# A change to a kernel

A Trainium2 kernel in raw Bass. Each change is traced through the code before it is run; then its result is given, and at the end why.

## The inputs

From the reference program:

~~~python
D_MODEL = 1024
BATCH = 1
SEQ = 1024
DEPTH = 1
RET_HEADS = 4
RET_HEAD_DIM = D_MODEL // 2 // RET_HEADS
RET_WIDTH = RET_HEADS * RET_HEAD_DIM
RET_CHUNK = 128
DN_HEADS = 4
DN_HEAD_DIM = D_MODEL // 2 // DN_HEADS
DN_WIDTH = DN_HEADS * DN_HEAD_DIM
DN_CHUNK = 64
CONV_WIDTH = 4
ROPE_THETA = 10000.0
N_GROUPS = 4
EXPERTS_PER_GROUP = 8
N_EXPERTS = N_GROUPS * EXPERTS_PER_GROUP
TOP_K = 2
D_EXPERT = D_MODEL // 2
N_MOD = 6
NORM_EPS = 1e-6
IN_COLS = 4 * RET_WIDTH + 4 * DN_WIDTH + 2 * DN_HEADS
GRID_W = 64
NA_HEAD_DIM = 64
NA_WIDTH = D_MODEL // 2
NA_HEADS = NA_WIDTH // NA_HEAD_DIM
NA_KH = 8
NA_KW = 16
GLA_HEADS = 4
GLA_VAL_WIDTH = D_MODEL - NA_WIDTH
GLA_DV = GLA_VAL_WIDTH // GLA_HEADS
GLA_DK = GLA_DV // 2
GLA_KEY_WIDTH = GLA_HEADS * GLA_DK
GLA_GATE_RANK = 16
GLA_GATE_NORM = 16.0
GLA_CHUNK = 64
D_MIX = NA_WIDTH + GLA_VAL_WIDTH
D_FF = 4 * D_MODEL
D_IN = sum(IN_SPLITS)
EPS = 1e-6
_drawn_inputs = setup_inputs
def setup_inputs(seed=0):
    out = dict(first_inputs(seed))
    for name, value in second_inputs(seed + 1).items():
        if name != "x":
            out[name + "_2"] = value
    return out
def setup_inputs(seed=0):
    import zlib
    import numpy as np
    out = dict(_drawn_inputs(seed))
    spreads = {}
    factors = {'dn_norm_w': 3.976,
     'norm2_w': 2.831,
     'b_group': 3.707,
     'b_expert': 5.624,
     'final_norm_w': 4.217,
     'ln_mix_g_2': 3.141,
     'na_rpb_2': 143.125,
     'gla_gate_bias_fwd_2': 4.309,
     'gla_gate_bias_bwd_2': 4.503,
     'gla_norm_g_2': 20.675,
     'ln_ff_g_2': 10.845,
     'ln_final_g_2': 21.625}
    for name, (base, spread) in spreads.items():
        noise = np.random.default_rng([zlib.crc32(name.encode()), seed]).standard_normal(out[name].shape)
        drawn = base * np.exp(spread * noise) if base else spread * noise
        out[name] = __import__('jax').numpy.asarray(drawn.astype(out[name].dtype))
    for name, factor in factors.items():
        out[name] = (out[name] * factor).astype(out[name].dtype)
    return out
~~~

## The kernel

This version passes the check below. Parts that the changes do not touch are left out, as marked.

~~~python
from contextlib import ExitStack, contextmanager
import numpy as np
import concourse.bass as bass
from concourse import mybir
F32 = mybir.dt.float32
I32 = mybir.dt.int32
U32 = mybir.dt.uint32
ALU = mybir.AluOpType
ACT = mybir.ActivationFunctionType
AX = mybir.AxisListType
ds = bass.ds
P = 128
T = 1024
D = 1024
NT = T // P
NK = D // P
BANK = 512
NEG = -1.0e30
EPS = 1e-6
RH = 4
DH = 128
RC = 128
DC = 64
GROUPS, PER_GROUP = 4, 8
NE = GROUPS * PER_GROUP
DE = D // 2
BLOCKS = 2 * T // P + NE
ROWS, W = 16, 64
KH, KW = 8, 16
NAH, NAD = 8, 64
DK, DV = 64, 128
DFF = 4 * D
NF = DFF // P
IN1 = 8 * 512 + 8
IN2 = 3 * 512 + 2 * 256 + 2 * 512 + 32
LEVELS = (1, 2, 4, 8, 16, 32)
def shape_constants():
# ... lines 38 to 47 left out
    c["chunk"] = same
    c["before"] = j < i[None, :]
    for b in LEVELS:
        c[f"level{b}"] = (i[None, :] // (2 * b) == j // (2 * b)) & (i[None, :] % (2 * b) >= b) & (j % (2 * b) < b)
# ... lines 52 to 58 left out
    c["token"] = j + P * np.arange(NT)[None, :]
    c["steps"] = np.repeat(P * np.arange(NT)[None, :], P, 0)
    c["inv_freq"] = np.repeat((np.float32(10000.0) ** (-np.arange(0, DH, 2, dtype=np.float32) / np.float32(DH)))[None, :], P, 0)
    q = i % W
# ... lines 63 to 67 left out
class Line:
    def __init__(self, k, name, step=1, credit=0, engine=None):
        self.k, self.step, self.count, self.engine = k, step, credit, engine
        self.sem = k.ctx.enter_context(k.nc.semaphore(name))
        self.name = name
        k.lines.append(self)
    def __call__(self, instruction):
        instruction.then_inc(self.sem, self.step)
        self.count += self.step
        loop = self.k.loop
        assert loop is None or self in loop.per, f"{self.name} is not among the loop's lines"
        return Mark(self, self.count, loop)
class Mark:
    def __init__(self, line, at, loop, ago=0):
        self.line, self.at, self.loop, self.ago = line, at, loop, ago
    def before(self, rounds):
        return Mark(self.line, self.at, self.loop, self.ago + rounds)
    def order(self):
        back = self.ago * self.loop.per[self.line] * self.line.step if self.loop else 0
        return (self.at - back) if self.loop is None or not self.loop.over else self.value()
    def value(self):
        if self.loop is None:
            return self.at
        per = self.loop.per[self.line] * self.line.step
        if self.loop.over:
            return self.at + (self.loop.n - 1) * per
        return self.loop.i * per + (self.at - self.ago * per)
class Rounds:
    def __init__(self, k, n, per):
        self.k, self.n, self.per, self.over = k, n, dict(per), False
    def __enter__(self):
        assert self.k.loop is None
        self.k.loop = self
        self.base = {line: line.count for line in self.per}
        self.fori = self.k.nc.Fori(0, self.n)
        self.i = self.fori.__enter__()
        return self
    def last(self, line, ago=1):
        return Mark(line, self.base[line] + self.per[line] * line.step, self, ago)
    def step(self, line, nth, ago=1):
        return Mark(line, self.base[line] + nth * line.step, self, ago)
    def __exit__(self, *failed):
        self.fori.__exit__(*failed)
        if failed[0] is None:
            made = {line: (line.count - self.base[line]) // line.step for line in self.per}
            assert made == self.per, "steps a round: " + ", ".join(f"{x.name} {n}" for x, n in made.items())
            for line, per in self.per.items():
                line.count = self.base[line] + self.n * per * line.step
            self.over = True
            self.k.loop = None
class Program:
    CREDIT = 256
    def __init__(self, nc, ctx, io, tap=None):
        self.nc, self.ctx, self.io, self.lines, self.loop, self.areas = nc, ctx, io, [], None, 0
        self.tap = tap
        self.v = Line(self, "vector_steps", credit=self.CREDIT, engine=nc.vector)
        self.a = Line(self, "scalar_steps", credit=self.CREDIT, engine=nc.scalar)
        self.p = Line(self, "tensor_steps", credit=self.CREDIT, engine=nc.tensor)
        self.g = Line(self, "gpsimd_steps", credit=self.CREDIT, engine=nc.gpsimd)
        for line in (self.v, self.a, self.p, self.g):
            line.engine.sem_inc(line.sem, self.CREDIT)
        self.slot = [Line(self, f"load_slot{n}", step=16) for n in range(10)]
        self.soft = [Line(self, f"soft_slot{n}", step=16) for n in range(5)]
        self.store = Line(self, "stores", step=16)
        self.passed = ctx.enter_context(nc.semaphore("waits_passed"))
    def area(self, shape, dtype=F32):
        self.areas += 1
        return self.nc.sbuf_tensor(f"area{self.areas}", list(shape), dtype)
    def wait(self, engine, *marks):
        latest = {}
        for m in marks:
            if m.line not in latest or m.order() > latest[m.line].order():
                latest[m.line] = m
        for m in latest.values():
            engine.wait_ge(m.line.sem, m.value())
    @contextmanager
    def only(self, engine, cond, line, steps):
        before = self.now(line)
        with engine.If(cond):
            yield
        assert line.count == before[0].at + steps * line.step
        with engine.Else():
            self.wait(engine, *before)
            engine.sem_inc(line.sem, steps * line.step)
    def settled(self, engine):
        engine.sem_inc(self.passed, 1)
    def now(self, *lines):
        return [Mark(x, x.count, self.loop) for x in lines]
    def meet(self):
        assert self.loop is None
        for engine in (self.nc.sync, self.nc.vector, self.nc.scalar, self.nc.tensor, self.nc.gpsimd):
            for line in self.lines:
                if line.count:
                    engine.wait_ge(line.sem, line.count)
    def rounds(self, n, **per):
        return Rounds(self, n, {self.named(k): c for k, c in per.items() if c})
    def named(self, k):
        lines = {"v": self.v, "a": self.a, "p": self.p, "g": self.g, "store": self.store}
        lines.update({f"s{n}": x for n, x in enumerate(self.slot)})
        lines.update({f"q{n}": x for n, x in enumerate(self.soft)})
        return lines[k]
    def take(self, line, after, chain):
        own = self.now(line) if chain else [m for m in after if m.line is line]
        self.wait(line.engine, *own, *[m for m in after if m.line is not line])
    def V(self, instruction, *args, after=(), chain=True, **kw):
        self.take(self.v, after, chain)
        return self.v(instruction(*args, **kw))
    def A(self, out, in_, func, after=(), chain=True, **kw):
        self.take(self.a, after, chain)
        return self.a(self.nc.scalar.activation(out, in_, func, **kw))
    def G(self, instruction, *args, after=(), **kw):
        self.take(self.g, after, True)
        return self.g(instruction(*args, **kw))
def wide(ap, axis, n):
    shape = list(ap.shape)
    shape.insert(axis, n)
    return ap.unsqueeze(axis).broadcast_to(shape)
def interleave(*streams):
    streams = list(streams)
    while streams:
        streams = [x for x in streams if next(x, x) is not x]
def spread(dram, n, parts=P):
    return bass.AP(dram.tensor, dram.offset, [[0, parts], [1, n]])
def rstd(k, out, total, n, m, eps=EPS):
    v = k.nc.vector
    m = k.V(v.tensor_scalar, out, total, 1.0 / n, eps, ALU.mult, ALU.add, after=[m])
    m = k.V(v.reciprocal, out, out, after=[m])
    return k.A(out, out, ACT.Sqrt, after=[m])
def norm_transpose(k, x, xT, scale, shift, xn_dram=None):
    nc = k.nc
    with ExitStack() as c:
        sq = c.enter_context(k.area([P, D], F32))
        xn = c.enter_context(k.area([P, D], F32))
        ss = c.enter_context(k.area([P, 2], F32))
        store = 1 if xn_dram is not None else 0
        with k.rounds(NT, a=2 + NK // 2, v=3 + NK // 2, p=2, q4=store) as r:
            i = r.i
            m = k.A(sq[:, :], x[:, ds(i, 1), :].squeeze(1), ACT.Square, accum_out=ss[:, 0:1], after=[r.step(k.v, 2)])
            m = rstd(k, ss[:, 1:2], ss[:, 0:1], D, m)
            before = [r.last(k.p)] + ([r.last(k.soft[4])] if store else [])
            m = k.V(nc.vector.tensor_scalar, xn[:, :], x[:, ds(i, 1), :].squeeze(1), ss[:, 1:2], None, ALU.mult,
                    after=[m] + before)
            if store:
                k.wait(nc.gpsimd, m)
                k.soft[4](nc.gpsimd.dma_start(xn_dram[ds(i * P, P), :], xn[:, :]))
            for half in range(2):
                bank = k.bank[half]
# ... lines 215 to 219 left out
                for q in range(4):
# ... lines 221 to 223 left out
                    if half == 0:
                        k.A(dst, src, ACT.Identity, scale=scale[:, f:f + 1],
                            bias=shift[:, f:f + 1] if shift is not None else 0.0, after=[t])
                    elif shift is not None:
                        k.V(nc.vector.tensor_scalar, dst, src, scale[:, f:f + 1], shift[:, f:f + 1],
                            ALU.mult, ALU.add, after=[t])
                    else:
                        k.V(nc.vector.tensor_scalar, dst, src, scale[:, f:f + 1], None, ALU.mult, after=[t])
    k.meet()
def load_columns(k, slot, wbuf, w, col, n, after=()):
    k.wait(k.nc.sync, *after)
    return k.slot[slot](k.nc.sync.dma_start(wbuf, w[:, ds(col, n)].rearrange("(k p) c -> p k c", p=P)))
def project(k, xT, w, col0, chunks, evacuate, v=0, a=0, g=0):
    nc = k.nc
    with ExitStack() as c:
        wbuf = [c.enter_context(k.area([P, NK, BANK], F32)) for _ in range(2)]
        def chunk(s, at, before, used):
            loaded = load_columns(k, s, wbuf[s][:, :, :], w, at * BANK + col0, BANK, after=used)
            for m in range(NT):
                k.wait(nc.tensor, *before(m))
                if m == 0:
                    k.wait(nc.tensor, loaded)
                for f in range(NK):
                    t = nc.tensor.matmul(k.bank[m][:, :], xT[:, f, m * P:(m + 1) * P], wbuf[s][:, f, :],
                                         start=f == 0, stop=f == NK - 1)
                evacuate(at, m, k.bank[m], k.p(t))
        if chunks % 2 == 0 and chunks > 2:
            with k.rounds(chunks // 2, p=2 * NT, v=2 * v, a=2 * a, g=2 * g, s0=1, s1=1) as r:
                chunk(0, r.i * 2, lambda m: [r.last(k.v), r.last(k.a)], [r.step(k.p, NT)])
                made = k.now(k.v, k.a)
                chunk(1, r.i * 2 + 1, lambda m: made, [r.last(k.p)])
        else:
            for n in range(chunks):
                made = k.now(k.v, k.a)
                chunk(n % 2, n, lambda m: made, k.now(k.p) if n > 1 else [])
    k.meet()
def modulation(k, mod, gates):
    nc, io = k.nc, k.io
    third = 2 * D
    with ExitStack() as c:
# ... lines 264 to 271 left out
        k.wait(nc.vector, bias, silu)
        with k.rounds(NK // 2, v=6, s0=1, s1=1, s2=1, s3=1, s4=1, s5=1) as r:
            for h in range(2):
                for j in range(3):
                    s = 3 * h + j
                    k.wait(nc.sync, r.step(k.v, s + 1))
                    m = k.slot[s](nc.sync.dma_start(wa[s][:, :], io["w_ada"][ds((r.i * 2 + h) * P, P), j * third:(j + 1) * third]))
                    part = acc[:, j * third:(j + 1) * third]
                    k.V(nc.vector.scalar_tensor_tensor, part, wa[s][:, :], cT[:, ds(r.i * 2 + h, 1)], part, ALU.mult, ALU.add,
                        after=[m, r.step(k.v, s - 2, ago=0) if h else r.step(k.v, s + 4)])
        done = k.now(k.v)
        k.wait(nc.tensor, *done)
        for j in range(6 * NK):
            t = nc.tensor.matmul(k.bank[0][:, j:j + 1], acc[:, j * P:(j + 1) * P], k.c("ones")[:, 0:1], start=True, stop=True)
        t = k.p(t)
        k.V(nc.vector.tensor_copy, mod[:, :], k.bank[0][:, 0:6 * NK], after=[t])
        for n, (gate, at) in enumerate(((gates[0], 2), (gates[1], 5))):
            for h in range(2):
                b = 1 + 2 * n + h
                t = k.p(nc.tensor.matmul(k.bank[b][:, :], k.c("ones"), acc[:, at * D + h * BANK:at * D + (h + 1) * BANK],
                                         start=True, stop=True))
                k.V(nc.vector.tensor_copy, gate[:, h * BANK:(h + 1) * BANK], k.bank[b][:, :], after=[t])
# ... lines 294 to 324 left out
def heads_norm(k, o, sq, ss, weight, gate, n, m, gate_mark):
    v = k.nc.vector
    h = o.shape[1]
    m = k.V(v.tensor_tensor, sq, o, o, ALU.mult, after=[m])
    m = k.V(v.tensor_reduce, ss, sq, AX.X, ALU.add, after=[m])
    m = rstd(k, ss, ss, n, m)
    m = k.V(v.tensor_tensor, o, o, wide(ss, 2, n), ALU.mult, after=[m])
    if weight is not None:
        m = k.V(v.tensor_tensor, o, o, wide(weight, 1, h), ALU.mult, after=[m])
    return k.V(v.tensor_tensor, o, o, gate, ALU.mult, after=[m, gate_mark])
def transposes(k, bank, src, n=4, after=()):
    nc = k.nc
    k.wait(nc.tensor, *after)
    for h in range(n):
        t = nc.tensor.transpose(bank[:, h * P:(h + 1) * P], src[:, h * P:(h + 1) * P], k.c("ident"))
    return k.p(t)
def retention(k, hT, mixT, cos, sin):
    nc, io = k.nc, k.io
    v = nc.vector
    with ExitStack() as c:
        sb = lambda *s: c.enter_context(k.area(list(s), F32))
        qkvg = sb(P, NT, 4 * BANK)
        def evacuate(chunk, m, bank, mark):
            dst = qkvg[:, m, ds(chunk * BANK, BANK)]
            if m % 2:
                k.V(v.tensor_copy, dst, bank[:, :], after=[mark])
            else:
                k.A(dst, bank[:, :], ACT.Copy, after=[mark])
        project(k, hT, io["w_in"], 0, 4, evacuate, v=4, a=4)
        qk, qkT, kw, t1, sT = sb(P, 2 * BANK), sb(P, 2 * BANK), sb(P, BANK), sb(P, 2 * BANK), sb(P, BANK)
# ... lines 355 to 358 left out
        gamma = [1.0 - 2.0 ** (-5.0 - h) for h in range(RH)]
        with k.rounds(NT, v=17, a=5, g=3, p=5) as r:
            i = r.i
            row = qkvg[:, ds(i, 1), :].squeeze(1)
# ... lines 363 to 421 left out
def delta(k, hT, mixT):
# ... lines 423 to 425 left out
    with ExitStack() as c:
# ... lines 427 to 430 left out
        def keep_z(chunk, m, bank, mark):
            k.A(z[:, m, :], bank[:, :], ACT.Silu, after=[mark])
# ... lines 433 to 444 left out
        with ExitStack() as c2:
# ... lines 446 to 450 left out
            for s in range(2):
                k.V(v.memset, raw[s][:, 0:3], 0.0, after=[m])
            k.wait(nc.scalar, *k.now(k.v))
            def use(r, j, s, banks, mark):
                m = k.A(raw[s][:, 3:3 + BANK], banks[0][:, :], ACT.Copy, after=[mark, r.last(k.v)])
# ... lines 456 to 501 left out
        qT, kT, kbT, qgT, eg, dec, B, at = (sb(P, BANK) for _ in range(8))
# ... lines 503 to 507 left out
        with k.rounds(NT, v=44, a=18, g=5, p=24) as r:
# ... lines 509 to 544 left out
            mB = k.V(v.tensor_tensor, B[:, :], k.bank[4][:, :], dec[:, :], ALU.mult, after=[t, md])
            mat = k.V(v.tensor_tensor, at[:, :], k.bank[5][:, :], dec[:, :], ALU.mult)
            mm = k.V(v.tensor_tensor, hd(BM[:, :]), hd(B[:, :]), wide(k.c("level1"), 1, RH), ALU.mult, after=[mB])
            mu = k.V(v.scalar_tensor_tensor, hd(U[:, :]), hd(BM[:, :]), -1.0, wide(k.c("ident"), 1, RH), ALU.mult, ALU.add, after=[mm])
            t = transposes(k, k.bank[6], BM[:, :], after=[mm])
            mx = k.V(v.scalar_tensor_tensor, hd(X[:, :]), hd(k.bank[6][:, :]), -1.0, wide(k.c("ident"), 1, RH), ALU.mult, ALU.add, after=[t])
            for b in LEVELS[1:]:
# ... lines 552 to 557 left out
                t = k.p(t)
                my = k.A(Y[:, :], k.bank[7][:, :], ACT.Copy, after=[t])
                k.wait(nc.tensor, my)
                for h in range(RH):
# ... lines 562 to 573 left out
            t = k.p(t)
            mw = k.A(nw[:, :], k.bank[7][:, :], ACT.Copy, scale=-1.0, after=[t])
            k.wait(nc.tensor, mw, mqg, mat)
            for q in range(2):
# ... lines 578 to 583 left out
                t = k.p(t)
                mv = k.A(vn[rows, :], k.bank[0][rows, :], ACT.Copy, after=[t])
                k.wait(nc.tensor, mv)
                for h in range(RH):
# ... lines 588 to 591 left out
                for h in range(RH):
                    s = slice(h * P, (h + 1) * P)
                    cs = slice(h * P + q * DC, h * P + (q + 1) * DC)
                    nc.tensor.matmul(k.bank[4][rows, s], qgT[:, cs], state[:, s], start=True, stop=False)
                    to = nc.tensor.matmul(k.bank[4][rows, s], at[rows, cs], vn[rows, s], start=False, stop=True)
                to = k.p(to)
                for h in range(RH):
                    s = slice(h * P, (h + 1) * P)
                    ms = k.V(v.scalar_tensor_tensor, state[:, s], state[:, s], gtot[:, q, ds(i, 1), h:h + 1].squeeze(1),
                             k.bank[1 + q][:, s], ALU.mult, ALU.add, after=[t, to] if h == 0 else [])
                k.wait(nc.tensor, ms)
            m = k.V(v.tensor_copy, o[:, :], k.bank[4][:, :], after=[to])
            m = heads_norm(k, hd(o[:, :]), hd(sq[:, :]), ss[:, :], dnw[:, :], hd(col(z, i)), DH, m, to)
            t = transposes(k, k.bank[5], o[:, :], after=[m])
            k.A(mixT[:, 4:6, ds(i * P, P)], k.bank[5][:, 0:2 * P].rearrange("p (h t) -> p h t", h=2), ACT.Copy, after=[t])
            k.A(mixT[:, 6:8, ds(i * P, P)], k.bank[5][:, 2 * P:].rearrange("p (h t) -> p h t", h=2), ACT.Copy)
    k.meet()
def residual(k, mixT, w, x, gate):
# ... lines 610 to 613 left out
        def add(chunk, m, bank, mark):
            dst = x[:, m, chunk * BANK:(chunk + 1) * BANK]
            if gate is None:
                k.V(nc.vector.tensor_tensor, dst, dst, bank[:, :], ALU.add, after=[mark])
                return
            t = tmp[m % 2]
            a = k.V(nc.vector.tensor_tensor, t[:, :], bank[:, :], gate[:, chunk * BANK:(chunk + 1) * BANK], ALU.mult,
                    after=[mark] + pending[m % 2])
            pending[m % 2] = [k.G(nc.gpsimd.tensor_tensor, dst, dst, t[:, :], ALU.add, after=[a])]
        project(k, mixT, w, 0, 2, add)
def route(k, h2T, gates, where, tokens, experts):
    nc, io = k.nc, k.io
    v = nc.vector
    NL = GROUPS + NE
    with ExitStack() as c:
        sb = lambda *s, dt=F32: c.enter_context(k.area(list(s), dt))
        wr, br = sb(P, NK, NL), sb(P, NL)
        lg, eq = sb(P, NT, NL), sb(P, NT, NE)
        gp, top, ix, ixf = sb(P, NT, 8), sb(P, NT, 8), sb(P, NT, 8, dt=U32), sb(P, NT, 8)
        sel = sb(P, NT, PER_GROUP)
        hot = sb(P, 2, NT, NE)
# ... lines 635 to 646 left out
        m = k.V(v.tensor_tensor, lg[:, :, :], k.bank[0][:, 0:NT * NL].rearrange("p (m e) -> p m e", m=NT),
                wide(br[:, :], 1, NT), ALU.add, after=[t, loaded])
        m1 = k.V(v.memset, gp[:, :, :], NEG)
        m = k.V(v.tensor_copy, gp[:, :, 0:GROUPS], lg[:, :, 0:GROUPS], after=[m, m1])
        for n in range(NT):
            mt = k.V(v.max, top[:, n, :], gp[:, n, :], after=[m])
            mi = k.V(v.max_index, ix[:, n, :], top[:, n, :], gp[:, n, :], after=[mt])
        m = k.V(v.tensor_copy, ixf[:, :, 0:1], ix[:, :, 0:1], after=[mi])
        m2 = k.V(v.tensor_tensor, gp[:, :, 0:GROUPS], gp[:, :, 0:GROUPS], top[:, :, 0:1].broadcast_to([P, NT, GROUPS]), ALU.subtract, after=[mi])
        m2 = k.A(gp[:, :, 0:GROUPS], gp[:, :, 0:GROUPS], ACT.Exp, after=[m2])
        mz = k.V(v.tensor_reduce, a1[:, :], gp[:, :, 0:GROUPS], AX.X, ALU.add, after=[m2])
        me = k.V(v.tensor_tensor, eq[:, :, 0:GROUPS], wide(k.c("row")[:, 0:GROUPS], 1, NT), ixf[:, :, 0:1].broadcast_to([P, NT, GROUPS]), ALU.is_equal, after=[m])
        for n in range(GROUPS):
            src = lg[:, :, GROUPS + n * PER_GROUP:GROUPS + (n + 1) * PER_GROUP]
            pick = eq[:, :, n:n + 1].broadcast_to([P, NT, PER_GROUP])
            if n == 0:
                ms = k.V(v.tensor_tensor, sel[:, :, :], src, pick, ALU.mult, after=[me])
            else:
                mp = k.V(v.tensor_tensor, both[:, :, 0:PER_GROUP], src, pick, ALU.mult, after=[ms])
                ms = k.V(v.tensor_tensor, sel[:, :, :], sel[:, :, :], both[:, :, 0:PER_GROUP], ALU.add, after=[mp])
# ... lines 667 to 681 left out
        for n in range(NT):
            for q in range(n + 1):
                t = nc.tensor.matmul(k.bank[1][:, n * NE:(n + 1) * NE], k.c("before" if q == n else "ones"), both[:, q, :],
                                     start=q == 0, stop=q == n)
        for q in range(NT):
# ... lines 687 to 690 left out
        first = sb(P, NE)
        m = k.V(v.tensor_tensor, cnt[:, :, :], k.bank[2][:, 0:NE].unsqueeze(2).broadcast_to([P, NE, NT]), wide(k.c("steps"), 1, NE), ALU.is_gt, after=[t])
        m = k.V(v.tensor_reduce, full[:, :], cnt[:, :, :], AX.X, ALU.add, after=[m])
        m = k.V(v.memset, upto[0][:, 0:16], 0.0)
# ... lines 695 to 700 left out
        m = k.V(v.tensor_tensor, first[:, :], total, full[:, :], ALU.subtract, after=[m])
        blk = sb(P, BLOCKS, NE)
        ef = sb(P, BLOCKS)
        m1 = k.V(v.tensor_tensor, blk[:, :, :], wide(total, 1, BLOCKS), k.c("row")[:, 0:BLOCKS].unsqueeze(2).broadcast_to([P, BLOCKS, NE]), ALU.is_le, after=[m])
        m1 = k.V(v.tensor_reduce, ef[:, :], blk[:, :, :], AX.X, ALU.add, after=[m1])
        m1 = k.V(v.tensor_scalar, ef[:, :], ef[:, :], float(NE - 1), None, ALU.min, after=[m1])
        k.V(v.tensor_copy, experts[:, 0:BLOCKS], ef[:, :], after=[m1])
        k.V(v.tensor_copy, experts[:, BLOCKS:], total[:, NE - 1:NE])
        rank, div, w2 = sb(P, NT), sb(P, NT), sb(P, NT, NE)
        row_of, blk_of = sb(P, NT, 2), sb(P, NT, 2)
        hp, hb = [sb(P, P) for _ in range(2)], [sb(P, BLOCKS) for _ in range(2)]
        pos = sb(P, NT, 2)
        ranks = k.bank[1][:, 0:NT * NE].rearrange("p (m e) -> p m e", m=NT)
        for j in range(2):
            m = k.V(v.tensor_tensor, w2[:, :, :], ranks, hot[:, j], ALU.mult, after=[m])
            mr = k.V(v.tensor_reduce, rank[:, :], w2[:, :, :], AX.X, ALU.add, after=[m])
            m = k.V(v.tensor_tensor, w2[:, :, :], wide(first[:, :], 1, NT), hot[:, j], ALU.mult, after=[mr])
            m = k.V(v.tensor_reduce, a1[:, :], w2[:, :, :], AX.X, ALU.add, after=[m])
            m = k.V(v.tensor_tensor, w2[:, :, 0:NT - 1], wide(rank[:, :], 2, NT - 1), wide(k.c("steps")[:, 1:NT], 1, NT), ALU.is_ge, after=[m])
            m = k.V(v.tensor_reduce, div[:, :], w2[:, :, 0:NT - 1], AX.X, ALU.add, after=[m])
            m = k.V(v.scalar_tensor_tensor, row_of[:, :, j:j + 1].squeeze(2), div[:, :], -float(P), rank[:, :], ALU.mult, ALU.add, after=[m])
            m = k.V(v.tensor_tensor, blk_of[:, :, j:j + 1].squeeze(2), div[:, :], a1[:, :], ALU.add, after=[m])
        m = k.V(v.scalar_tensor_tensor, pos[:, :, :], blk_of[:, :, :], float(P), row_of[:, :, :], ALU.mult, ALU.add, after=[m])
        k.V(v.tensor_copy, where[:, :, :], pos[:, :, :], after=[m])
        t = None
        for n in range(NT):
            for j in range(2):
                free = [t] if t is not None else []
                m1 = k.V(v.tensor_scalar, hp[j][:, :], k.c("row"), row_of[:, n, j:j + 1], None, ALU.is_equal, after=[m] + free)
                m2 = k.V(v.tensor_scalar, hb[j][:, :], k.c("row")[:, 0:BLOCKS], blk_of[:, n, j:j + 1], k.c("token")[:, n:n + 1],
                         ALU.is_equal, ALU.mult)
                k.wait(nc.tensor, m1, m2)
                t = k.p(nc.tensor.matmul(k.bank[3][:, 0:BLOCKS], hp[j][:, :], hb[j][:, :], start=n + j == 0, stop=n + j == NT))
        k.V(v.tensor_copy, tokens[:, 0:BLOCKS], k.bank[3][:, 0:BLOCKS], after=[t])
        k.V(v.memset, tokens[:, BLOCKS:], 0)
    k.meet()
def experts_pass(k, scale, shift, tokens, experts, xn, ys):
    nc, io = k.nc, k.io
    v, pe, sy, gp = nc.vector, nc.tensor, nc.sync, nc.gpsimd
    with ExitStack() as c:
        sb = lambda *s, dt=F32: c.enter_context(k.area(list(s), dt))
        w1 = [sb(P, NK, DE) for _ in range(2)]
        w3 = [sb(P, NK, DE) for _ in range(2)]
        w2 = [sb(P, DE // P, D) for _ in range(2)]
        rows = [sb(P, D) for _ in range(2)]
        idx = [sb(P, 1, dt=U32) for _ in range(2)]
        xsT = [sb(P, NK, P) for _ in range(2)]
        act, hid, hidT = (sb(P, DE) for _ in range(3))
        y = [sb(P, D) for _ in range(2)]
        PE_STEPS, ACT_STEPS, VEC_STEPS = 6, 7, 6
        def gather(at, s, after):
            m = k.G(gp.tensor_copy, idx[s][:, :], tokens[:, ds(at, 1)], after=after + k.now(k.soft[s]))
            k.wait(gp, m)
            k.settled(gp)
            return k.soft[s](gp.indirect_dma_start(out=rows[s][:, :], out_offset=None, in_=xn[:, :],
                                                   in_offset=bass.IndirectOffsetOnAxis(ap=idx[s][:, 0:1], axis=0)))
        def turn(s, half):
            return transposes(k, k.bank[half], rows[s][:, half * BANK:(half + 1) * BANK])
        def rows_out(s, half, t, before):
            for q in range(4):
                f = half * 4 + q
                src = k.bank[half][:, q * P:(q + 1) * P]
                if half:
                    m = k.V(v.tensor_scalar, xsT[s][:, f, :], src, scale[:, f:f + 1], shift[:, f:f + 1], ALU.mult, ALU.add,
                            after=[t] + before)
                else:
                    m = k.A(xsT[s][:, f, :], src, ACT.Identity, scale=scale[:, f:f + 1], bias=shift[:, f:f + 1], after=[t] + before)
            return m
        used_t = pe.value_load(experts[0:1, BLOCKS:BLOCKS + 1], min_val=0, max_val=BLOCKS)
        used_s = sy.value_load(experts[0:1, BLOCKS:BLOCKS + 1], min_val=0, max_val=BLOCKS)
        got = gather(0, 0, [])
        k.wait(pe, got)
        for half in range(2):
            rows_out(0, half, turn(0, half), [])
        k.wait(pe, *k.now(k.v, k.a))
        with k.rounds(BLOCKS // 2, s0=2, s1=2, s2=1, s3=1, q0=1, q1=1, q2=1, q3=1, g=2,
                      v=2 * VEC_STEPS, a=2 * ACT_STEPS, p=2 * PE_STEPS) as r:
            for s in range(2):
                at = r.i * 2 + s
                n = 1 - s
                there = used_s > at
                e = sy.value_load(experts[0:1, ds(at, 1)], min_val=0, max_val=NE - 1)
                for m in (r.step(k.p, PE_STEPS * s + 2), *k.now(k.slot[s], k.slot[2 + s])):
                    k.wait(sy, m)
                    k.settled(sy)
                k.slot[s](sy.dma_start(w1[s][:, :, :], io["w1"][ds(e, 1)].squeeze(0).rearrange("(k p) f -> p k f", p=P),
                                       cond=there, bounds_check="skip_entire_dma"))
                up = k.slot[s](sy.dma_start(w3[s][:, :, :], io["w3"][ds(e, 1)].squeeze(0).rearrange("(k p) f -> p k f", p=P),
                                            cond=there, bounds_check="skip_entire_dma"))
                k.wait(sy, r.step(k.p, PE_STEPS * s + 6))
                k.settled(sy)
                down = k.slot[2 + s](sy.dma_start(w2[s][:, :, :], io["w2"][ds(e, 1)].squeeze(0).rearrange("(k p) f -> p k f", p=P),
                                                  cond=there, bounds_check="skip_entire_dma"))
                got = gather(at + 1, n, [r.step(k.p, PE_STEPS * n + 5) if n else r.step(k.p, 5)])
                with k.only(pe, used_t > at, k.p, PE_STEPS):
                    if s:
                        k.wait(pe, up, rowed[0], rowed[1])
                    else:
                        k.wait(pe, up, r.step(k.a, ACT_STEPS + 5), r.step(k.v, VEC_STEPS + 5))
                    ts = []
                    for j, w in enumerate((w1[s], w3[s])):
                        for f in range(NK):
                            t = pe.matmul(k.bank[2 + j][:, :], xsT[s][:, f, :], w[:, f, :], start=f == 0, stop=f == NK - 1)
                        ts.append(k.p(t))
                    k.wait(pe, got)
                    t0 = turn(n, 0)
                    k.wait(pe, Mark(k.v, k.v.count + 1, r))
                    th = transposes(k, k.bank[4], hid[:, :])
                    t1 = turn(n, 1)
                    k.wait(pe, Mark(k.a, k.a.count + 6, r), down)
                    for h in range(2):
                        for f in range(DE // P):
                            t = pe.matmul(k.bank[5 + h][:, :], hidT[:, f * P:(f + 1) * P], w2[s][:, f, h * BANK:(h + 1) * BANK],
                                          start=f == 0, stop=f == DE // P - 1)
                    td = k.p(t)
                ma = k.A(act[:, :], k.bank[2][:, :], ACT.Silu, after=[ts[0], Mark(k.v, k.v.count - 5, r)])
                k.V(v.tensor_tensor, hid[:, :], act[:, :], k.bank[3][:, :], ALU.mult, after=[ma, ts[1]])
                rowed = [rows_out(n, 0, t0, [ts[1]]), rows_out(n, 1, t1, [ts[1]])]
                k.A(hidT[:, :], k.bank[4][:, :], ACT.Copy, after=[th])
                m1 = k.A(y[s][:, 0:BANK], k.bank[5][:, :], ACT.Copy, after=[td, r.last(k.soft[2 + s])])
                m2 = k.V(v.tensor_copy, y[s][:, BANK:], k.bank[6][:, :], after=[td, r.last(k.soft[2 + s])])
                k.wait(gp, m1, m2)
                k.soft[2 + s](gp.dma_start(ys[ds(at * P, P), :], y[s][:, :]))
    k.meet()
def combine(k, x, gates, where, ys, gate2, norm_w):
    nc = k.nc
    v = nc.vector
    with ExitStack() as c:
        sb = lambda *s, dt=F32: c.enter_context(k.area(list(s), dt))
        y = [[sb(P, D) for _ in range(2)] for _ in range(2)]
        idx = [[sb(P, 1, dt=U32) for _ in range(2)] for _ in range(2)]
        sq, ss = sb(P, D), sb(P, 2)
        with k.rounds(NT // 2, q0=2, q1=2, v=18, a=4) as r:
            for s in range(2):
                n = r.i * 2 + s
                xt = x[:, ds(n, 1), :].squeeze(1)
                for j in range(2):
                    mi = k.V(v.tensor_copy, idx[s][j][:, :], where[:, ds(n, 1), j:j + 1].squeeze(1), after=[r.last(k.soft[s])])
                    k.wait(nc.gpsimd, mi)
                    k.settled(nc.gpsimd)
                    got = k.soft[s](nc.gpsimd.indirect_dma_start(
                        out=y[s][j][:, :], out_offset=None, in_=ys[:, :],
                        in_offset=bass.IndirectOffsetOnAxis(ap=idx[s][j][:, 0:1], axis=0)))
                gt = gates[:, ds(n, 1), :].squeeze(1)
                m = k.V(v.tensor_scalar, y[s][0][:, :], y[s][0][:, :], gt[:, 0:1], None, ALU.mult, after=[got])
                m = k.V(v.scalar_tensor_tensor, y[s][0][:, :], y[s][1][:, :], gt[:, 1:2], y[s][0][:, :], ALU.mult, ALU.add, after=[m])
                m = k.V(v.tensor_tensor, y[s][0][:, :], y[s][0][:, :], gate2[:, :], ALU.mult, after=[m])
                mx = k.V(v.tensor_tensor, xt, xt, y[s][0][:, :], ALU.add, after=[m])
                m = k.A(sq[:, :], xt, ACT.Square, accum_out=ss[:, 0:1], after=[mx])
                m = rstd(k, ss[:, 1:2], ss[:, 0:1], D, m)
                k.V(v.scalar_tensor_tensor, xt, xt, ss[:, 1:2], norm_w[:, :], ALU.mult, ALU.mult, after=[m])
    k.meet()
def neighbourhood(k, nT, mixT, scratch):
    nc, io = k.nc, k.io
    v = nc.vector
    pairs = NAH // 2
    dr_w = (2 * KH - 1) * W
    with ExitStack() as c:
        sb = lambda *s: c.enter_context(k.area(list(s), F32))
        qkT = sb(P, 2 * pairs, T)
        val = sb(P, ROWS, BANK)
        def keep(r, j, s, banks, mark):
            m = k.A(qkT[:, ds(j, 1), 0:BANK].squeeze(1), banks[0][:, :], ACT.Copy, after=[mark])
            k.V(v.tensor_copy, qkT[:, ds(j, 1), BANK:].squeeze(1), banks[1][:, :], after=[mark])
        channels(k, nT, io["w_in_2"], 0, 2 * pairs, keep, p=2, v=2, a=2)
        k.meet()
        def keep_v(chunk, m, bank, mark):
            k.A(val[:, 2 * m, :], bank[:, :], ACT.Copy, after=[mark])
        project(k, nT, io["w_in_2"], 2 * BANK, 1, keep_v, a=NT)
        vv = val[:, :, :].rearrange("p (m t) c -> p m t c", t=2)
        for lo, hi, src in ((0, W, vv[W:P, 0:NT, 0, :]), (W, P, vv[0:W, 1:NT, 0, :])):
            n = NT if lo == 0 else NT - 1
            m = k.slot[0](nc.sync.dma_start(vv[lo:hi, 0:n, 1, :], src))
        bias = sb(P, pairs, dr_w)
        RW = 2 * W - 1
        k.slot[1](nc.sync.dma_start(scratch, wide(io["rpb"], 2, W)))
        k.wait(nc.sync, *k.now(k.slot[1]))
        for h in range(NAH):
            src = bass.AP(scratch.tensor, scratch.offset + h * (2 * KH - 1) * W * RW + W - 1, [[RW - 1, W], [W * RW, 2 * KH - 1], [1, W]])
            dst = bias[(h % 2) * W:(h % 2 + 1) * W, h // 2, :].rearrange("p (r c) -> p r c", c=W)
            m = k.slot[0](nc.sync.dma_start(dst, src))
        q2 = [sb(P, P) for _ in range(2)]
        sc = [sb(P, KH * W) for _ in range(2)]
        pT = [sb(P, KH * W) for _ in range(2)]
        ob = [sb(P, P) for _ in range(2)]
        st = [sb(P, 4) for _ in range(2)]
        for s in range(2):
            k.V(v.memset, q2[s][:, :], 0.0, after=[m])
        for p in range(pairs):
            b3 = bias[:, p, :].rearrange("p (r c) -> p r c", c=W)
            k.V(v.tensor_tensor, b3, b3, wide(k.c("window"), 1, 2 * KH - 1), ALU.add)
        k.meet()
        with k.rounds(ROWS, p=4 * pairs, v=5 * pairs, a=6 * pairs) as r:
            done = {}
            i = r.i
            lo = window_start(k, i)
            dr = k.nc.snap(lo - i + (KH - 1), min_val=0, max_val=KH - 1)
            for p in range(pairs):
                s = p % 2
                b = 4 * s
                before = done.get(s, [r.last(k.p)])
                k.A(q2[s][0:W, 0:W], qkT[0:W, p, ds(i * W, W)], ACT.Copy, scale=NAD ** -0.5, after=before)
                m = k.A(q2[s][W:P, W:P], qkT[W:P, p, ds(i * W, W)], ACT.Copy, scale=NAD ** -0.5)
                k.wait(nc.tensor, m, *(done.get(s) or [r.last(k.v), r.last(k.a)]))
                t = k.p(nc.tensor.matmul(k.bank[b][:, :], q2[s][:, :], qkT[:, pairs + p, ds(lo * W, KH * W)], start=True, stop=True))
                m = k.V(v.tensor_tensor, sc[s][:, :], k.bank[b][:, :], bias[:, p, ds(dr * W, KH * W)], ALU.add, after=[t])
                m = k.V(v.tensor_reduce, st[s][:, 0:1], sc[s][:, :], AX.X, ALU.max, after=[m])
# ... lines 908 to 916 left out
                t = k.p(t)
                m = k.A(ob[s][:, :], k.bank[b + 2][:, 0:P], ACT.Copy, scale=st[s][:, 3:4], after=[t, mr])
                k.wait(nc.tensor, m)
                t = k.p(nc.tensor.transpose(k.bank[b + 3][:, 0:P], ob[s][:, :], k.c("ident")))
                k.A(mixT[0:W, p, ds(i * W, W)], k.bank[b + 3][0:W, 0:W], ACT.Copy, after=[t])
                m = k.A(mixT[W:P, p, ds(i * W, W)], k.bank[b + 3][W:P, W:P], ACT.Copy)
                done[s] = [m, mr, t]
    k.meet()
def window_start(k, i):
    lo = (i - KH // 2) * (i >= KH // 2) - (i - (ROWS - KH // 2)) * (i >= ROWS - KH // 2)
    return k.nc.snap(lo, min_val=0, max_val=ROWS - KH)
def log_sigmoid(k, out, x, t, m):
    v = k.nc.vector
    m = k.A(t, x, ACT.Abs, after=[m])
    m = k.A(t, t, ACT.Exp, scale=-1.0, after=[m])
    m = k.A(t, t, ACT.Ln, bias=1.0, after=[m])
    m = k.V(v.scalar_tensor_tensor, out, x, 0.0, t, ALU.min, ALU.subtract, after=[m])
    return k.V(v.tensor_scalar, out, out, 1.0 / 16.0, None, ALU.mult, after=[m])
def gla(k, nT, mixT):
# ... lines 936 to 938 left out
    RANK = 16
    hd = lambda ap, d=DH: ap.rearrange("p (h d) -> p h d", d=d)
    with ExitStack() as c:
        sb = lambda *s: c.enter_context(k.area(list(s), F32))
        qkvr = sb(P, NT, 3 * BANK)
        def keep(chunk, m, bank, mark):
            if chunk == 2:
                k.A(qkvr[:, m, 2 * BANK:], bank[:, :], ACT.Silu, after=[mark])
            else:
                k.V(v.tensor_copy, qkvr[:, m, chunk * BANK:(chunk + 1) * BANK], bank[:, :], after=[mark])
        project(k, nT, io["w_in_2"], 3 * BANK, 3, keep)
# ... lines 950 to 983 left out
        for back in (False, True):
            sums, mask = ("after", "behind") if back else ("upto", "upto")
            zero = k.V(v.memset, state[:, :, :], 0.0, after=k.now(k.p))
            k.wait(nc.tensor, zero)
            with k.rounds(NT, p=9 if back else 8, v=25 if back else 18, a=8 if back else 5, g=1) as r:
                i = nc.snap((NT - 1) - r.i, min_val=0, max_val=NT - 1) if back else r.i
                row = qkvr[:, ds(i, 1), :].squeeze(1)
                ml = k.V(v.tensor_copy, lt[:, :], la[int(back)][:, ds(i, 1), :].squeeze(1), after=[r.last(k.p)])
                mv = k.A(vt[:, :], row[:, BANK:2 * BANK], ACT.Copy, after=[r.last(k.p)])
                k.wait(nc.tensor, ml, mv, r.last(k.v), r.last(k.a))
                nc.tensor.matmul(k.bank[0][:, 0:KW2], k.c(sums), lt[:, :], start=True, stop=True)
# ... lines 995 to 1062 left out
def mlp_up(k, nT, uT):
    nc = k.nc
    def use(r, j, s, banks, mark):
        for h in range(2):
            dst = uT[:, ds(j, 1), h * BANK:(h + 1) * BANK].squeeze(1)
            m = k.A(dst, banks[h][:, :], ACT.Relu, after=[mark])
            k.V(nc.vector.tensor_tensor, dst, dst, banks[h][:, :], ALU.mult, after=[m])
    channels(k, nT, k.io["w_ff1"], 0, NF, use, p=2, v=4, a=4)
    k.meet()
def mlp_down(k, uT, x_dram, out_dram):
    nc = k.nc
    v = nc.vector
    with ExitStack() as c:
# ... lines 1076 to 1079 left out
        with k.rounds(NK, s0=1, s1=1, s2=1, q4=1, p=4, a=1, v=3) as r:
            cols = ds(r.i * P, P)
            t = None
            k.wait(nc.sync, r.last(k.soft[4]))
            mx = k.slot[2](nc.sync.dma_start(xc[:, :, :], x_dram[:, cols].rearrange("(m p) c -> p m c", p=P)))
            for s in range(2):
                k.wait(nc.sync, r.step(k.p, s + 1))
                rows = k.io["w_ff2"][s * (DFF // 2):(s + 1) * (DFF // 2), cols]
                loaded = k.slot[s](nc.sync.dma_start(w[s][:, :, :], rows.rearrange("(f p) c -> p f c", p=P)))
                k.wait(nc.tensor, loaded, *([r.last(k.v), r.last(k.a)] if s == 0 else []))
                for f in range(NF // 2):
                    for h in range(2):
# ... lines 1092 to 1117 left out
def load_rows(k, x, dram):
    return k.slot[8](k.nc.sync.dma_start(x[:, :, :], dram.rearrange("(m p) c -> p m c", p=P)))
def build(nc, io, out, tap=None):
    with ExitStack() as ctx:
# ... lines 1122 to 1124 left out
        k.bank = [ctx.enter_context(nc.psum_tensor(f"bank{n}", [P, BANK], F32)) for n in range(8)]
# ... lines 1126 to 1129 left out
        at, where_const = 0, {}
# ... lines 1131 to 1134 left out
        xn_rows = nc.dram_tensor("xn_rows", [T, D], F32, kind="Internal").ap()
        y_rows = nc.dram_tensor("y_rows", [BLOCKS * P, D], F32, kind="Internal").ap()
        x_rows = [nc.dram_tensor(f"x_rows{n}", [T, D], F32, kind="Internal").ap() for n in range(4)]
        rpb_rows = nc.dram_tensor("rpb_rows", [NAH, 2 * KH - 1, W, 2 * W - 1], F32, kind="Internal").ap()
# ... lines 1139 to 1145 left out
        where, tokens = sb(P, NT, 2, dt=U32), sb(P, BLOCKS + 1, dt=U32)
        experts = sb(P, BLOCKS + 1, dt=I32)
        hT = sb(P, NK, T)
        def with_x(source, *steps):
            with k.area([P, NT, D], F32) as x:
                loaded = load_rows(k, x, source)
                k.wait(nc.vector, loaded)
                k.wait(nc.scalar, loaded)
                for step in steps:
                    step(x)
                k.meet()
        def to(dram):
            def step(x):
                k.wait(nc.sync, *k.now(k.v, k.g))
                k.store(nc.sync.dma_start(dram.rearrange("(m p) c -> p m c", p=P), x[:, :, :]))
            return step
# ... lines 1162 to 1222 left out
def kernel(**inputs):
    import concourse.bacc as bacc
    from concourse.bass_utils import run_bass_kernel_spmd as run
    arrays = arrays_of({n: np.asarray(v) for n, v in inputs.items()})
    nc = bacc.Bacc("TRN2", target_bir_lowering=False, num_devices=1)
    io = {n: nc.dram_tensor(f"in_{n}", a.shape, mybir.dt.from_np(a.dtype), kind="ExternalInput").ap() for n, a in arrays.items()}
    out = nc.dram_tensor("out", [1, T, D], F32, kind="ExternalOutput").ap()
    build(nc, io, out)
    result = run(nc, [{f"in_{n}": a for n, a in arrays.items()}], core_ids=[0])
    return result.results[0]["out"]
~~~

## The check

Each version is built for the chip and then run in the instruction-level simulator with its race detector on. The run must end, and the outputs must be finite and agree with the reference within bounds. A version can fail by a data race, a semaphore race, a deadlock, NaN or inf, wrong values, a read of memory that it has not written, or a refusal by the build. The simulator fills memory that was never written with NaN and refuses most reads of bytes that still belong to an earlier tile.

## Change 1, to the kernel above

~~~diff
--- before.py
+++ after.py
@@ -124,11 +124,11 @@
         self.a = Line(self, "scalar_steps", credit=self.CREDIT, engine=nc.scalar)
         self.p = Line(self, "tensor_steps", credit=self.CREDIT, engine=nc.tensor)
         self.g = Line(self, "gpsimd_steps", credit=self.CREDIT, engine=nc.gpsimd)
-        for line in (self.v, self.a, self.p, self.g):
+        self.slot = [Line(self, f"load_slot{n}", step=16, credit=self.CREDIT, engine=nc.sync) for n in range(10)]
+        self.store = Line(self, "stores", step=16, credit=self.CREDIT, engine=nc.sync)
+        for line in self.lines:
             line.engine.sem_inc(line.sem, self.CREDIT)
-        self.slot = [Line(self, f"load_slot{n}", step=16) for n in range(10)]
         self.soft = [Line(self, f"soft_slot{n}", step=16) for n in range(5)]
-        self.store = Line(self, "stores", step=16)
         self.passed = ctx.enter_context(nc.semaphore("waits_passed"))
     def area(self, shape, dtype=F32):
         self.areas += 1
@@ -141,13 +141,13 @@
         for m in latest.values():
             engine.wait_ge(m.line.sem, m.value())
     @contextmanager
-    def only(self, engine, cond, line, steps):
+    def only(self, engine, cond, line, steps, after=()):
         before = self.now(line)
         with engine.If(cond):
             yield
         assert line.count == before[0].at + steps * line.step
         with engine.Else():
-            self.wait(engine, *before)
+            self.wait(engine, *before, *after)
             engine.sem_inc(line.sem, steps * line.step)
     def settled(self, engine):
         engine.sem_inc(self.passed, 1)
@@ -749,7 +749,7 @@
         y = [sb(P, D) for _ in range(2)]
         PE_STEPS, ACT_STEPS, VEC_STEPS = 6, 7, 6
         def gather(at, s, after):
-            m = k.G(gp.tensor_copy, idx[s][:, :], tokens[:, ds(at, 1)], after=after + k.now(k.soft[s]))
+            m = k.G(gp.tensor_copy, idx[s][:, :], tokens[:, ds(at, 1)], after=after)
             k.wait(gp, m)
             k.settled(gp)
             return k.soft[s](gp.indirect_dma_start(out=rows[s][:, :], out_offset=None, in_=xn[:, :],
@@ -773,7 +773,7 @@
         for half in range(2):
             rows_out(0, half, turn(0, half), [])
         k.wait(pe, *k.now(k.v, k.a))
-        with k.rounds(BLOCKS // 2, s0=2, s1=2, s2=1, s3=1, q0=1, q1=1, q2=1, q3=1, g=2,
+        with k.rounds(BLOCKS // 2, s0=2, s1=2, s2=1, s3=1, s4=1, s5=1, q0=1, q1=1, g=2,
                       v=2 * VEC_STEPS, a=2 * ACT_STEPS, p=2 * PE_STEPS) as r:
             for s in range(2):
                 at = r.i * 2 + s
@@ -792,7 +792,7 @@
                 down = k.slot[2 + s](sy.dma_start(w2[s][:, :, :], io["w2"][ds(e, 1)].squeeze(0).rearrange("(k p) f -> p k f", p=P),
                                                   cond=there, bounds_check="skip_entire_dma"))
                 got = gather(at + 1, n, [r.step(k.p, PE_STEPS * n + 5) if n else r.step(k.p, 5)])
-                with k.only(pe, used_t > at, k.p, PE_STEPS):
+                with k.only(pe, used_t > at, k.p, PE_STEPS, after=[got]):
                     if s:
                         k.wait(pe, up, rowed[0], rowed[1])
                     else:
@@ -817,10 +817,10 @@
                 k.V(v.tensor_tensor, hid[:, :], act[:, :], k.bank[3][:, :], ALU.mult, after=[ma, ts[1]])
                 rowed = [rows_out(n, 0, t0, [ts[1]]), rows_out(n, 1, t1, [ts[1]])]
                 k.A(hidT[:, :], k.bank[4][:, :], ACT.Copy, after=[th])
-                m1 = k.A(y[s][:, 0:BANK], k.bank[5][:, :], ACT.Copy, after=[td, r.last(k.soft[2 + s])])
-                m2 = k.V(v.tensor_copy, y[s][:, BANK:], k.bank[6][:, :], after=[td, r.last(k.soft[2 + s])])
-                k.wait(gp, m1, m2)
-                k.soft[2 + s](gp.dma_start(ys[ds(at * P, P), :], y[s][:, :]))
+                m1 = k.A(y[s][:, 0:BANK], k.bank[5][:, :], ACT.Copy, after=[td, r.last(k.slot[4 + s])])
+                m2 = k.V(v.tensor_copy, y[s][:, BANK:], k.bank[6][:, :], after=[td, r.last(k.slot[4 + s])])
+                k.wait(nc.scalar, m1, m2)
+                k.slot[4 + s](nc.scalar.dma_start(ys[ds(at * P, P), :], y[s][:, :]))
     k.meet()
 def combine(k, x, gates, where, ys, gate2, norm_w):
     nc = k.nc
~~~

### Trace

1. The diff, hunk by hunk.
- `Program.__init__`: the ten `slot` lines and `store` get a credit of 256 and `engine=nc.sync`. `for line in self.lines` increments all fifteen semaphores made so far. `soft` is made afterwards without credit.
- `only`: a new `after`, waited in the `Else` arm.
- `gather`: the wait `k.now(k.soft[s])` before `idx[s]` is rewritten goes away.
- `rounds` in `experts_pass`: s4 and s5 come in, q2 and q3 go out.
- `k.only(..., after=[got])`: the skipping PE now waits for the gather.
- The `ys` stores move from gpsimd and `soft[2 + s]` to scalar and `slot[4 + s]`. `k.wait(gp, m1, m2)` goes with them.

2. Do the credits shift any count? `Line` starts `count` at 256 and the engine adds 256, so the first load on a slot is marked 272, met only by credit plus sixteen. 256 is a multiple of 16. The Trainium skill's DMA page says that a DMA's semaphore must be 0 at its first DMA use. These semaphores are 256, or are still receiving the credit. The sums are monotone, and a wait for 272 cannot be met without both parts, so the arithmetic holds. Whether a tool enforces the zero is not printed. This stays a small risk.

3. Is the round bookkeeping right? Each half does one `k.slot[4 + s](...)`, so slots 4 and 5 make one step a round, matching s4=1 and s5=1. `soft[0]` and `soft[1]` each get one gather. `soft[2]` and `soft[3]` are no longer called in the loop. The assertion `made == self.per` holds.

4. Is the y store ordered? Round 0: `r.last(k.slot[4 + s])` is base + 16 - 16 = base, already reached. Round 1 waits for base + 16, the whole store of round 0, before `y[s]` is rewritten. Middle and last rounds follow alike. The read side has `k.wait(nc.scalar, m1, m2)`. Scalar may issue a plain store (HWDGE), y is in SBUF and ys in DRAM. `meet` waits for both slots before `combine` reads `ys`. Closed.

5. Can scalar's new wait close a cycle? `m2` on vector needs `td`, the older store and earlier vector work. Its `hid` needs `ma`, issued earlier on scalar. Nothing vector needs for `m2` lies behind the store on scalar's queue. PE's next block needs the earlier `rowed` marks. No cycle.

6. Is `idx[s]` safe without the soft wait? For s=0, gpsimd rewrites `idx[1]` after `r.step(k.p, 11)` of the previous round. PE waited `got` of the previous s=0 block before step 3 of that round, or in the `Else` arm through `after=[got]`. Thus step 11 implies that the old gather landed. For s=1, `idx[0]`: the previous round's gather is waited before step 9, and gpsimd has already passed the wait for 11. In round 0, the first gather is covered by `k.wait(pe, got)` before the first turn. Closed for `idx`, skipped blocks included.

7. What did the removed `k.wait(gp, m1, m2)` order besides y? It sat on gpsimd between the s=0 gather and the s=1 gather of each round. `m1` waits for `td`, so in the old code the s=1 gather came after all PE work up to step 6 of its own round. The rows buffers now depend on p waits alone.

8. `rows[0]` in a middle round, i=5. The s=1 gather writes it. Its last readers are `turn(0, 0)` and `turn(0, 1)` in round 4's s=1 block, steps 9 and 11. The gather's own wait is `r.step(k.p, 5)` of round 4, too early. But the s=0 gather on the same queue waited for step 11 of round 4. That closes it. `rows[1]` was last read at step 5 of round 4, also below 11. The last round is the same.

9. `rows[0]` in round 0. Before the loop, `turn(0, 0)` and `turn(0, 1)` each make one p step. Call the count on entry b: `turn(0, 0)` is b-1 and `turn(0, 1)` is b. The s=0 gather waits for b + 11 - 12 = b-1. The s=1 gather waits for b + 5 - 12 = b-7. So gpsimd has seen only the first turn. The second turn reads `rows[0][:, 512:1024]`, and the s=1 gather writes all of `rows[0]`.

10. Does anything else order that pair? `k.wait(pe, got)` orders the first gather before the turns, not the turns before the next gather. `k.wait(pe, *k.now(k.v, k.a))` holds PE, not gpsimd. In `gather`, the wait on `m` and the chained `k.now(k.g)` are gpsimd's own steps. The s=0 gather writes `rows[1]`. Nothing printed makes `Rounds.__enter__` a barrier: it calls only `nc.Fori`, and the kernel orders across its loops with marks and `meet`. The engines are independent streams by the Trainium skill's overview. PE program order puts b after b-1, but waiting for b-1 gives nothing about b. In the old code `m1` and `m2` of s=0 covered exactly this. In time, the second turn normally finishes early, as gpsimd first makes an index and a whole gather; a checker that looks at order would still find the pair open.

11. Remaining places. `xsT`, `hid`, `hidT` and banks 0 to 6 are guarded by marks between PE, scalar and vector that did not pass through gpsimd. Bank 6: `m2` precedes the next block's `hid` on vector, for which PE waits. The weight loads on sync keep their p waits. The `Else` arm waits for `got`, issued by gpsimd after the previous round's step 11, so it cannot block on itself. The slot users in left-out lines cannot be checked; their counts shift together with the credit.

12. Weighing. The counts, the y store and `idx` hold. The one order that disappeared is in round 0: the read of `rows[0]` by `turn(0, 1)` (step b) against the gather of s=1, whose gpsimd queue waited only to b-1. The forecast is a data race on `rows[0]`, found by the detector although the accesses are likely apart in time. The nonzero DMA semaphore ranks behind it. Some doubt remains over how finely the detector credits a wait that arrives after b has been reached.

Verdict before the run: it fails with a data race (chance of passing: 36 in 100).

### Result

The version failed with a data race.

~~~text
RaceCondition: Single-core race (core 0)
WRITE(area141) without proper synchronization with prior op READ(area141) which is PE instruction #2393, but this WRITE is only synchronized with PE instructions through #2392. The current op is SDMA packets on SWDGE queue 0 (qPoolDynamic) engines 0,1,2,3,4,5,6,7,8,9,10,11,12,13,14,15 (#10 on engine 0).
Prior Instruction I-4882 :  PE Matmult out=[dt.float32@bank1_set:[[512, 128], [1, 128]]] in=[dt.float32@area1_set:[[2722, 128], [1, 128]], dt.float32@area141_set+512:[[1024, 128], [1, 128]]] start_tensor_calc=True stop_tensor_calc=True is_transpose=True tile_size=(128, 128) tile_position=(0, 0) 
Current Instruction I-5256 :  PL DMACopy out=[dt.float32@area141_set:[[1024, 128], [1, 1024]]] in=[dt.float32@xn_rows_set:[[1024, 1024], [1, 1024]], dt.uint32@area143_set:[[1, 128], [1, 1]], R[Pool_last_index_5254]] queue=qPoolDynamic mode=Copy oob_is_err=True cce_op=AluOpType.bypass single_packet=False ant_dge_precooked=False  update:S[soft_slot0]+=16
~~~

## Trying a fix

Step 9 found this: `area141` is `rows[0]`, the read at +512 in #2393 (I-4882) opens `turn(0, 1)`, and the write I-5256 into `soft_slot0` is the s=1 gather, ordered only through #2392, b-1. Its own wait must reach b, which `r.last(k.p)` supplies in round 0.

~~~diff
--- before.py
+++ after.py
@@ -792,5 +792,5 @@
                 down = k.slot[2 + s](sy.dma_start(w2[s][:, :, :], io["w2"][ds(e, 1)].squeeze(0).rearrange("(k p) f -> p k f", p=P),
                                                   cond=there, bounds_check="skip_entire_dma"))
-                got = gather(at + 1, n, [r.step(k.p, PE_STEPS * n + 5) if n else r.step(k.p, 5)])
+                got = gather(at + 1, n, [r.step(k.p, PE_STEPS * n + 5) if n else r.last(k.p)])
                 with k.only(pe, used_t > at, k.p, PE_STEPS, after=[got]):
                     if s:
~~~

In round 0 `r.last(k.p)` is b + 12 - 12 = b, so the second turn precedes the gather. Later it names step 12 of the previous round, past the reads at steps 9 and 11. PE reaches that step without this gather, so no cycle arises, and no count changes. The y stores, `idx` and the `Else` arm appear ordered. What remains is a fault later in the run that the stop concealed, perhaps on a credited slot in left-out lines; that weighs little. Chance of passing: 88 in 100.

The patched version passed the check.

The run confirms that ordering the s=1 gather after b removes the race; no second fault showed. The patched version was not run on a chip. The patch cures the fault. After round 0 its own wait asks for step 12 where 11 would do, so that gather may no longer overlap the previous round's last PE step. The order need not come from the gather's own wait, as the try has it: a gpsimd wait for PE's count before `k.rounds` would reach b too, and the s=0 gather's wait for step 11 covers the later rounds.

## Why change 1 failed

A wait for one step of PE's count says nothing about the next; the rule comes from the code and the message. Before the change, `k.wait(gp, m1, m2)` in the s=0 half protected the read, since `m1` waits for `td`, step b+6. The order is missing on a chip too. Whether the write would in fact overtake a transpose there was not tried.

The trace in hindsight. The forecast was right. Steps 7 and 9 decided it, and they hold. The result settles the doubt in step 12 about the detector: it credits PE only up to the step waited for. Step 2's doubt, a DMA semaphore that is not 0 at first DMA use, is not answered for a chip: the patched version keeps the 256 credits and passed in the simulator, while the Trainium skill's DMA page still asks for 0. Step 11 left the other slot users open because their lines are left out; the check met no fault in them.

To carry over. When a wait leaves an engine's queue, with a store that moves or alone, list the later work on that queue that the wait also ordered. Recompute the first round's `step` marks against readers placed before the loop, since a mark one round back can land short of them, here by a single step on the s=0 gather's wait.
